# A change to a kernel

A Trainium2 kernel in Tile. Each change is traced through the code before it is run; then its result is given, and at the end why.

## The inputs

From the reference program:

~~~python
D_MODEL = 1024
BATCH = 1
SEQ = 256
DEPTH = 2
CTX_LEN = 256
GRID_W = 64
HEAD_DIM = 64
ROPE_BASE = 10000.0
EPS = 1e-6
BLOCK = 128
DIFF_HEADS = D_MODEL // (2 * HEAD_DIM)
DIFF_V_DIM = 2 * HEAD_DIM
HY_WIDTH = D_MODEL
HY_BANDS = 16
HY_EMB_DIM = 1 + 2 * HY_BANDS
HY_FF = 64
HY_FAST_DECAY = 0.3
HY_SLOW_DECAY = 1.5
HY_TARGET = 1e-2
SHORT_CONV = 3
SWA_Q_HEADS = D_MODEL // HEAD_DIM
SWA_KV_HEADS = 4
SWA_GROUP = SWA_Q_HEADS // SWA_KV_HEADS
WINDOW = 128
N_BRANCH = 3
N_EXPERTS = 16
D_EXPERT = 1024
CAPACITY_FACTOR = 2
IN_WIDTHS = (DIFF_HEADS * 2 * HEAD_DIM, DIFF_HEADS * 2 * HEAD_DIM, DIFF_HEADS * DIFF_V_DIM,
             3 * HY_WIDTH, SWA_Q_HEADS * HEAD_DIM, SWA_KV_HEADS * HEAD_DIM, SWA_KV_HEADS * HEAD_DIM,
             N_BRANCH * D_MODEL)
D_IN = sum(IN_WIDTHS)
kernel_name = "hybrid_diffattn_hyena_swa_ecmoe_dit"
_drawn_inputs = setup_inputs
def setup_inputs(seed: int = 0) -> dict:
    key = jax.random.key(seed)
    ks = jax.random.split(key, 28)
    D, L = D_MODEL, DEPTH
    def nrm(k, shape, s):
        return jax.random.normal(k, shape, jnp.float32) * s
    return {
        'x': nrm(ks[0], (BATCH, SEQ, D), 1.0),
        'c': nrm(ks[1], (BATCH, D), 1.0),
        'ctx': nrm(ks[2], (BATCH, CTX_LEN, D), 1.0),
        'c_ctx': nrm(ks[3], (D,), 1.0),
        'w_mod': nrm(ks[4], (L, D, 6 * D), 0.5 * D ** -0.5),
        'b_mod': nrm(ks[5], (L, 6 * D), 0.02),
        'norm1_g': 1.0 + nrm(ks[6], (L, D), 0.02),
        'norm2_g': 1.0 + nrm(ks[7], (L, D), 0.02),
        'w_in': nrm(ks[8], (L, D, D_IN), D ** -0.5),
        'diff_lambda': nrm(ks[9], (L, 4, HEAD_DIM), 0.1),
        'diff_subln_g': 1.0 + nrm(ks[10], (L, DIFF_V_DIM), 0.02),
        'hy_conv_w': nrm(ks[11], (L, SHORT_CONV, 3 * HY_WIDTH), SHORT_CONV ** -0.5),
        'hy_conv_b': nrm(ks[12], (L, 3 * HY_WIDTH), 0.02),
        'hy_ff_w1': nrm(ks[13], (L, HY_EMB_DIM, HY_FF), HY_EMB_DIM ** -0.5),
        'hy_ff_b1': nrm(ks[14], (L, HY_FF), 0.02),
        'hy_ff_w2': nrm(ks[15], (L, HY_FF, HY_FF), HY_FF ** -0.5),
        'hy_ff_b2': nrm(ks[16], (L, HY_FF), 0.02),
        'hy_ff_w3': nrm(ks[17], (L, HY_FF, 2 * HY_WIDTH), HY_FF ** -0.5),
        'hy_sin_freq': 1.0 + nrm(ks[18], (L, HY_FF), 0.02),
        'hy_bias': nrm(ks[19], (L, HY_WIDTH), 1.0),
        'swa_sink': nrm(ks[20], (L, SWA_Q_HEADS), 0.5),
        'w_branch': nrm(ks[21], (L, N_BRANCH, D, D), D ** -0.5),
        'w_out': nrm(ks[22], (L, D, D), D ** -0.5),
        'router_w': nrm(ks[23], (L, D, N_EXPERTS), D ** -0.5),
        'moe_w1': nrm(ks[24], (L, N_EXPERTS, D, D_EXPERT), D ** -0.5),
        'moe_w3': nrm(ks[25], (L, N_EXPERTS, D, D_EXPERT), D ** -0.5),
        'moe_w2': nrm(ks[26], (L, N_EXPERTS, D_EXPERT, D), D_EXPERT ** -0.5),
        'final_g': 1.0 + nrm(ks[27], (D,), 0.02),
    }
def setup_inputs(seed=0):
    import zlib
    import numpy as np
    out = dict(_drawn_inputs(seed))
    spreads = {}
    factors = {'norm1_g': 4.652,
     'norm2_g': 6.616,
     'diff_lambda': 6.986,
     'diff_subln_g': 64.0,
     'hy_conv_b': 4.914,
     'hy_ff_b1': 8.0,
     'hy_ff_b2': 8.0,
     'hy_sin_freq': 8.0,
     'swa_sink': 8.0,
     'final_g': 9.661}
    for name, (base, spread) in spreads.items():
        noise = np.random.default_rng([zlib.crc32(name.encode()), seed]).standard_normal(out[name].shape)
        drawn = base * np.exp(spread * noise) if base else spread * noise
        out[name] = __import__('jax').numpy.asarray(drawn.astype(out[name].dtype))
    for name, factor in factors.items():
        out[name] = (out[name] * factor).astype(out[name].dtype)
    return out
~~~

## The kernel

This version passes the check below. Parts that the changes do not touch are left out, as marked.

~~~python
import math
from collections import deque
from contextlib import ExitStack
import numpy as np
import concourse.bass as bass
import concourse.tile as tile
from concourse import mybir
from concourse._compat import with_exitstack
F32 = mybir.dt.float32
F32R = mybir.dt.float32r
BF = mybir.dt.bfloat16
I32 = mybir.dt.int32
AF = mybir.ActivationFunctionType
OP = mybir.AluOpType
AX = mybir.AxisListType
D = 1024
KT = 8
T = 256
L = 2
NE = 16
CAP = 32
HD = 64
NH = 8
EPS = 1e-6
WINDOW = 128
GRID_W = 64
D_IN = 10752
O_DQ, O_DK, O_DV, O_HY, O_SQ, O_SK, O_SV, O_GT = 0, 1024, 2048, 3072, 6144, 7168, 7424, 7680
MAGIC = 12582912.0
PI_IN = 3.1415925
SWAP = list(range(16, 32)) + list(range(16))
BUFS = {"a16": 9, "a4": 8, "a2": 8, "a1": 3, "t": 24}
# ... lines 33 to 54 left out
    fc, fs = np.cos(t[:, None] * w[None, :]), np.sin(t[:, None] * w[None, :])
    dft = np.stack([fc, fs, fc.T / 256.0, fs.T / 256.0])
    dft = dft.reshape(4, 2, 128, 256).transpose(2, 0, 1, 3).astype(f)
    tl = np.linspace(0.0, 1.0, T, dtype=f)[:, None]
    wl = (f(2.0 * math.pi) * np.arange(T, dtype=f)[:, None] / f(T)).astype(f)
    fb = np.linspace(1e-4, 15, 16, dtype=f)[None, :]
    a = (fb * wl).astype(np.float64)
    emb = np.concatenate([tl.astype(np.float64), np.cos(a), -np.sin(a)], axis=-1).T.astype(f)
# ... lines 63 to 66 left out
    def __init__(self):
        self.free = []
        self.owed = 0
    def grow(self, slab):
        for i in range(8):
            self.free.append((slab, i))
    def alloc(self, task=None):
        if task is not None:
            task.used += 1
            assert task.used <= task.need
            self.owed -= 1
        slab, i = self.free.pop(0)
        return Slot(self, task, slab, i)
class Slot:
    def __init__(self, arena, task, slab, i):
        self.arena, self.task, self.slab, self.i = arena, task, slab, i
        self.ap = slab[:, i, :]
    def v(self, *shape):
        n = int(np.prod(shape))
        ap = self.ap[:, 0:n]
        if len(shape) == 1:
            return ap
        names = "abcd"[:len(shape)]
        kw = {c: m for c, m in zip(names[1:], shape[1:])}
        return ap.rearrange(f"p ({' '.join(names)}) -> p {' '.join(names)}", **kw)
    def drop(self):
        self.arena.free.append((self.slab, self.i))
        if self.task is not None:
            self.task.used -= 1
            self.arena.owed += 1
class Task:
    def __init__(self, group, gen, need):
        self.group, self.need, self.used = group, need, 0
        self.ready = 0.0
        self.gen = gen(self)
class Background:
    def __init__(self, width=4, rate=0.8):
        self.wait, self.live = deque(), deque()
        self.width, self.rate = width, rate
        self.credit = 0.0
        self.now = 0.0
        self.arena = Arena()
    def add(self, group, gen, need=0):
        self.wait.append(Task(group, gen, need))
    def start(self):
        ar = self.arena
        while self.wait and len(self.live) < self.width and \
                len(ar.free) - ar.owed >= self.wait[0].need:
            t = self.wait.popleft()
            ar.owed += t.need
            t.ready = self.now
            self.live.append(t)
    def step(self, t):
        t0 = self.now
        try:
            t.ready = next(t.gen)
            t.ready = self.now + t.ready
        except StopIteration:
            assert t.used == 0
            self.arena.owed -= t.need
            self.live.remove(t)
        self.credit -= self.now - t0
    def force(self):
        self.start()
        self.step(min(self.live, key=lambda t: t.ready))
    def pump(self, ns):
        self.credit = min(self.credit + ns * self.rate, 3000.0)
        self.start()
        if self.credit > 0:
            for t in self.live:
                if t.ready <= self.now:
                    self.step(t)
                    break
    def idle(self, ns):
        end = self.now + ns
        while True:
            self.start()
            t = min(self.live, key=lambda t: t.ready, default=None)
            if t is None or t.ready > end:
                break
            self.now = max(self.now, t.ready)
            self.step(t)
        self.now = max(self.now, end)
        self.credit = 0.0
    def slot(self):
        while len(self.arena.free) - self.arena.owed < 1:
            self.force()
        return self.arena.alloc()
    def drain(self, group):
        while any(t.group == group for t in (*self.live, *self.wait)):
            self.force()
class Block:
    def __init__(self, srcs, hl, n, evac, pre=None):
        self.srcs, self.hl, self.n, self.evac, self.pre = srcs, hl, n, evac, pre
class Kernel:
    def __init__(self, ctx, tc, A, out, dbg=None, layers=L, stop=None):
        self.tc, self.nc, self.A, self.out, self.dbg = tc, tc.nc, A, out, dbg or {}
        self.layers, self.stop = layers, stop
        self.cnt = 0
        self.one = ctx.enter_context(tc.tile_pool(name="one", bufs=1))
        self.pool = ctx.enter_context(tc.tile_pool(name="rot", bufs=1))
        self.ps = ctx.enter_context(tc.tile_pool(name="ps", bufs=1, space=bass.MemoryType.PSUM))
        self.dram = ctx.enter_context(tc.tile_pool(name="scr", bufs=1, space=bass.MemoryType.DRAM))
# ... lines 170 to 172 left out
        self.flip = 0
        self.dft = None
    def sb(self, tag, shape, dt=F32, name="w"):
        self.cnt += 1
        return self.pool.tile(shape, dt, name=f"{name}_{self.cnt}", tag=tag, bufs=BUFS[tag])
    def keep(self, shape, dt=F32, name="k"):
        self.cnt += 1
        return self.one.tile(shape, dt, name=f"{name}_{self.cnt}")
    def bank(self, shape, tag="b"):
        self.cnt += 1
        return self.ps.tile(shape, F32, name=f"p_{self.cnt}", tag=tag, bufs={"b": 5, "d": 2, "m": 1}[tag])
    def tiny(self, n, dt=F32):
        return self.sb("t", [128, n], dt, "t")
    def mm(self, out, lhsT, rhs, start, stop, tiles=1):
        n = int(np.prod(out.shape[1:]))
        self.bg.now += max(56.0, n * (1.67 if lhsT.dtype == F32 else 0.42)) / tiles
        self.nc.tensor.matmul(out, lhsT=lhsT, rhs=rhs, start=start, stop=stop, skip_group_check=tiles > 1)
    def mm3(self, out, a, b, start, stop):
        (ah, al), (bh, bl) = a, b
        self.mm(out, ah, bh, start, False)
        self.mm(out, ah, bl, False, False)
        self.mm(out, al, bh, False, stop)
    def tr(self, out, in_):
        n = in_.shape[0]
        self.bg.now += 119.0
        self.nc.tensor.transpose(out, in_, self.ident[:n, :n])
    def acopy(self, out, in_, scale=1.0):
        self.nc.scalar.activation(out, in_, AF.Copy, scale=scale)
    def vcopy(self, out, in_):
        self.nc.vector.tensor_copy(out, in_)
    def copy(self, out, in_):
        self.flip ^= 1
        (self.acopy if self.flip else self.vcopy)(out, in_)
    def tt(self, out, a, b, op, eng=None):
        (eng or self.nc.vector).tensor_tensor(out=out, in0=a, in1=b, op=op)
    def stt(self, out, in0, scalar, in1, op0, op1):
        self.nc.vector.scalar_tensor_tensor(out=out, in0=in0, scalar=scalar, in1=in1, op0=op0, op1=op1)
    def ts(self, out, in0, s1, s2, op0, op1=None, eng=None):
        eng = eng or self.nc.vector
        if op1 is None:
            eng.tensor_scalar(out, in0, s1, None, op0=op0)
        else:
            eng.tensor_scalar(out, in0, s1, s2, op0=op0, op1=op1)
    def split(self, hi, lo, src, eng=None):
        self.acopy(hi, src)
        self.tt(lo, src, hi.bitcast(F32), OP.subtract, eng)
    def dump(self, name, ap):
        if name in self.dbg:
            self.nc.sync.dma_start(self.dbg[name], ap)
    def rsqrt(self, out, ssum, n, inv):
        nc = self.nc
        x = self.tiny(n)
        self.ts(x, ssum, inv, EPS, OP.mult, OP.add)
        sh = self.tiny(n, I32)
        self.ts(sh, x.bitcast(I32), 1, None, OP.logical_shift_right)
        yi = self.tiny(n, I32)
        self.ts(yi, sh, -1.0, 1597463007.0, OP.mult, OP.add)
        xh = self.tiny(n)
        self.ts(xh, x, -0.5, None, OP.mult)
        y = yi.bitcast(F32)
        for i in range(3):
            a = self.tiny(n)
            self.tt(a, y, y, OP.mult)
            self.tt(a, a, xh, OP.mult)
            o = out if i == 2 else self.tiny(n)
            self.stt(o, a, 1.5, y, OP.add, OP.mult)
            y = o
    def setup(self, bl):
        nc, A = self.nc, self.A
        sync, pool = nc.sync.dma_start, nc.gpsimd.dma_start
        self.cst = self.keep([128, 672], name="cst")
        sync(self.cst, A["cst"])
        self.ident = self.cst[:, 0:128]
        self.ropec = self.cst[:, 128:384]
        self.ropes = self.cst[:, 384:640]
        self.iota1 = self.cst[:, 640:672]
        xt = self.sb("a16", [128, 4, D], name="xtok")
        for i in range(4):
            sync(xt[:, i, :], A["x" if i < 2 else "ctx"][0, i % 2 * 128:(i % 2 + 1) * 128, :])
        cc = self.sb("a2", [16, 128], name="cc")
        sync(cc[0:8], A["c"].rearrange("b (k p) -> (b k) p", p=128))
        sync(cc[8:16], A["c_ctx"].rearrange("(k p) -> k p", p=128))
        hyr = self.sb("a1", [6, 64], name="hyr")
        for j, n in enumerate(("hy_sin_freq", "hy_ff_b1", "hy_ff_b2")):
            sync(hyr[2 * j:2 * j + 2], A[n])
        self.modc = [self.keep([128, 6, KT, 2], name=f"mod{l}") for l in range(L)]
        self.mod_raw = {}
        wm = []
        for i in range(4):
            t = self.sb("a16", [128, 2, 2 * D], name="wm0")
            if i == 3:
                self.load_block(bl[0])
            sync(t, A["w_mod"][0].rearrange("(k p) n -> p k n", p=128)[:, 2 * i:2 * i + 2, 0:2 * D])
            wm += [t[:, 0], t[:, 1]]
            if i == 0:
# ... lines 268 to 270 left out
            if i == 1:
                ra, rb = self.sb("a2", [128, 128], name="ra"), self.sb("a2", [128, 128], name="rb")
                r = 0
                at = {}
                for n in ("norm1_g", "norm2_g", "hy_bias", "hy_conv_b", "diff_subln_g"):
                    v = A[n].rearrange("l (k p) -> (l k) p", p=128)
                    sync(ra[r:r + v.shape[0]], v)
                    at[n] = r
                    r += v.shape[0]
                at["final_g"] = r
                sync(ra[r:r + 8], A["final_g"].rearrange("(k p) -> k p", p=128))
                sync(rb[0:96], A["b_mod"].rearrange("l (k p) -> (l k) p", p=128))
        for b in bl[1:3]:
            self.load_block(b)
        self.ones = self.keep([128, 128], name="ones")
        nc.vector.memset(self.ones, 1.0)
        self.onesb = self.keep([128, 128], BF, name="onesb")
        nc.vector.memset(self.onesb, 1.0)
        self.sc = self.keep([128, KT, 32], name="sc")
        nc.vector.memset(self.sc, 0.0)
        p = self.bank([128, 16])
        self.tr(p, cc)
        cT, th = self.tiny(16), self.tiny(16)
        self.vcopy(cT, p)
        nc.scalar.activation(th, cT, AF.Tanh, scale=0.5)
        self.stt(cT, th, 1.0, cT, OP.add, OP.mult)
        for s in range(2):
            self.ts(self.sc[:, :, s], cT[:, s * 8:(s + 1) * 8], 0.5, None, OP.mult)
        xT = self.sb("a16", [128, KT, 512], name="xT")
        self.xT = xT
        pss = self.bank([128, 4], "m")
        sq = {}
        for k in range(KT + 2):
            if k < KT:
                p = self.bank([128, 512], "d" if k % 3 == 2 else "b")
                for i in range(4):
                    self.tr(p[:, i * 128:(i + 1) * 128], xt[:, i, k * 128:(k + 1) * 128])
                self.copy(xT[:, k, :], p)
                sq[k] = self.sb("a2", [128, 512], name="sq")
                nc.scalar.activation(sq[k], xT[:, k, :], AF.Square)
            if k >= 2:
                self.ss_add(pss, sq.pop(k - 2), k - 2, 4)
        p = self.bank([128, 8])
        self.tr(p[0:64, 0:6], hyr)
        self.vcopy(self.hyc, p[0:64, 0:6])
        rinv = self.tiny(4)
        self.rsqrt(rinv, pss, 4, 1.0 / D)
        rbc = self.bcast_rows(rinv, 4)
        self.spill = self.dram.tile([128, KT, 512], F32, name="spill")
        sync(self.spill, xT)
        q = self.keep([128, 202 + 144], name="prm")
        p = self.bank([128, 202])
        self.tr(p[:, 0:106], ra[0:106])
        self.tr(p[:, 106:202], rb[0:96])
        self.vcopy(q[:, 0:202], p)
        self.prm = []
        for l in range(L):
            def at8(n, c=8):
                return q[:, at[n] + l * c:at[n] + (l + 1) * c]
            self.prm.append(dict(bmod=q[:, 106 + 48 * l:154 + 48 * l], n1=at8("norm1_g"), n2=at8("norm2_g"),
                                 hyb=at8("hy_bias"), cb=at8("hy_conv_b", 24), subg=at8("diff_subln_g", 1),
                                 fin=q[:, at["final_g"]:at["final_g"] + 8],
                                 cw=q[:, 202 + 72 * l:274 + 72 * l].rearrange("p (j k) -> p j k", j=3)))
        acc = [self.bank([128, 256], "d") for _ in range(2)]
        self.bg.idle(3000.0)
        for k in range(KT):
            for v in range(2):
                for c in range(4):
                    self.mm(acc[v][c * 32:(c + 1) * 32, :], self.sc[:, k, :], wm[k][:, v * D + c * 256:v * D + (c + 1) * 256],
                            k == 0, k == KT - 1, 4)
            self.bg.idle(2000.0)
            if k == 5:
                self.split_block(bl[0])
        for v in (1, 0):
            self.mod_out(0, v, acc[v])
        self.mod_G(0, 1)
        self.split_block(bl[1])
        self.make_h(rbc, 0)
        self.split_block(bl[2])
        self.tri = self.keep([128, 128], BF, name="tri")
        self.mask = self.keep([128, 2, 256], BF, name="mask")
        self.identb = self.keep([128, 128], BF, name="identb")
        self.sink = self.keep([128, 32], name="sink")
        self.nsink = self.keep([128, 32], name="nsink")
        self.wr = self.keep([128, L, KT, NE], name="wr")
        self.nlam = self.keep([128, L], name="nlam")
        self.gsub = self.keep([128, L], name="gsub")
        self.bg.add("setup", lambda task: self.late(q))
    def late(self, q):
        nc, A = self.nc, self.A
        dma = nc.sync.dma_start
        rc = [self.sb("a2", [128, 128], name="rc") for _ in range(2)]
        for l in range(L):
            dma(rc[l][0:72], A["hy_conv_w"][l].rearrange("j (k p) -> (j k) p", p=128))
        lamr = self.sb("a2", [128, 512], name="lamr")
        dma(lamr, A["diff_lambda"].rearrange("l a d -> (l a d)").partition_broadcast(128))
        dma(self.sink, A["swa_sink"].rearrange("l h -> (l h)").partition_broadcast(128))
        dma(self.wr.rearrange("p l k e -> p (l k) e"), A["router_w"].rearrange("l (k p) e -> p (l k) e", p=128))
        st2 = [self.sb("a2", [128, 320], name="st2") for _ in range(2)]
        for i in range(2):
            dma(st2[i], A["cst2"][:, i * 320:(i + 1) * 320])
        yield 4000.0
        self.ts(self.nsink, self.sink, -1.0, None, OP.mult)
        m = self.mask.rearrange("p a b -> p (a b)")
        self.vcopy(self.tri, st2[0][:, 0:128])
        self.vcopy(m[:, 0:192], st2[0][:, 128:320])
        self.vcopy(m[:, 192:512], st2[1])
        self.vcopy(self.identb, self.ident)
        p = self.bank([128, 144])
        for l in range(L):
            self.tr(p[:, 72 * l:72 * l + 72], rc[l][0:72])
        self.vcopy(q[:, 202:346], p)
        lv = lamr.rearrange("p (l a d) -> p l a d", l=L, a=4)
        pr = self.sb("a2", [128, L, 2, 64], name="pr")
        self.tt(pr, lv[:, :, 0:4:2, :], lv[:, :, 1:4:2, :], OP.mult)
        sm = self.tiny(4)
        nc.vector.reduce_sum(sm.rearrange("p (l a) -> p l a", l=L), pr, axis=AX.X)
        ex = self.tiny(4)
        nc.scalar.activation(ex, sm, AF.Exp)
        for l in range(L):
            li = 0.8 - 0.6 * math.exp(-0.3 * l)
            self.stt(self.nlam[:, l:l + 1], ex[:, 2 * l + 1:2 * l + 2], -li, ex[:, 2 * l:2 * l + 1], OP.add, OP.subtract)
            self.ts(self.gsub[:, l:l + 1], self.prm[l]["subg"], 1.0 - li, None, OP.mult)
        yield 0.0
    def ss_add(self, pss, sq, k, nt):
        for i in range(nt):
            self.mm(pss[:, i:i + 1], sq[:, i * 128:(i + 1) * 128], self.ones[:, 0:1], k == 0 and i == 0,
                    k == KT - 1 and i == nt - 1)
    def bcast_rows(self, r, nt):
        p = self.bank([128, nt * 128], "m")
        for i in range(nt):
            dg = self.sb("a1", [128, 128], name="dg")
            self.ts(dg, self.ident, r[:, i:i + 1], None, OP.mult)
            self.mm(p[:, i * 128:(i + 1) * 128], self.ones, dg, True, True)
        return p
    def mod_load(self, l, v, k):
        t = self.sb("a4", [128, D], name="wm")
        self.nc.sync.dma_start(t, self.A["w_mod"][l, k * 128:(k + 1) * 128, v * D:(v + 1) * D])
        self.mod_raw[l, v, k] = t
# ... lines 410 to 423 left out
    def mod_out(self, l, v, acc):
        m = self.sb("a1", [128, 256], name="mrow")
        self.vcopy(m, acc)
        p = self.bank([128, 2, 4, 32])
        for i in range(2):
            self.tr(p[:, i].rearrange("p c j -> p (c j)"), m[:, i * 128:(i + 1) * 128])
        o = self.modc[l][:, v].rearrange("p (c i) s -> p c i s", i=2)
        b = self.prm[l]["bmod"][:, v * 8:(v + 1) * 8].rearrange("p (c i) -> p c i", i=2)
        for i in range(2):
            self.tt(o[:, :, i, :], p[:, i, :, 0:2], b[:, :, i, None].to_broadcast([128, 4, 2]), OP.add)
    def mod_G(self, l, v):
        g = self.prm[l]["n1" if v == 1 else "n2"]
        m = self.modc[l][:, v]
        self.stt(m, m, 1.0, g[:, :, None].to_broadcast([128, KT, 2]), OP.add, OP.mult)
    def mod_rest(self):
        vs = [(0, 2), (0, 3), (0, 4), (0, 5), (1, 0), (1, 1), (1, 2), (1, 3), (1, 4), (1, 5)]
        self.mod_load(0, 2, 0)
        yield 3000.0
        for i, (l, v) in enumerate(vs):
            yield from self.mod_vec(l, v, vs[i + 1] if i < len(vs) - 1 else None)
            if v in (1, 4):
                self.mod_G(l, v)
            if (l, v) == (0, 4):
                self.router_prep(0)
            if (l, v) == (1, 4):
                self.router_prep(1)
    def router_prep(self, l):
        if l == 0:
            self.gw, self.cr = {}, {}
        ns = 2 if l < L - 1 else 1
        gw = self.keep([128, ns, KT, NE], name="gw")
        cr = self.keep([128, ns, NE], name="cr")
        p = self.bank([128, ns, NE])
        for s in range(ns):
            self.tt(gw[:, s], self.wr[:, l], self.modc[l][:, 4, :, s:s + 1].to_broadcast([128, KT, NE]), OP.mult)
            for k in range(KT):
                sh = self.sb("a1", [128, 128], name="shb")
                self.ts(sh, self.ones, self.modc[l][:, 3, k, s:s + 1], None, OP.mult)
                self.mm(p[:, s], sh, self.wr[:, l, k, :], k == 0, k == KT - 1)
        self.vcopy(cr, p)
        self.gw[l], self.cr[l] = gw, cr
    def dft_consts(self):
        t = self.sb("a16", [128, 2, 4, 2, 256], F32R, name="dfth")
        for j in range(2):
            raw = self.sb("a4", [128, 2, 2, 256], name="dftr")
            self.nc.sync.dma_start(raw, self.A["dft"][:, 2 * j:2 * j + 2])
            self.split(t[:, 0, 2 * j:2 * j + 2], t[:, 1, 2 * j:2 * j + 2], raw)
        self.dft = [(t[:, 0, j], t[:, 1, j]) for j in range(4)]
    def sin_layer(self, p, l, j, a, n, z):
        f, b = self.hyc[:, l:l + 1], self.hyc[:, 2 * j + l:2 * j + l + 1]
        self.ts(a, p, b, f, OP.add, OP.mult)
        self.ts(n, a, 1.0 / (2.0 * math.pi), MAGIC, OP.mult, OP.add)
        self.ts(n, n, MAGIC, None, OP.subtract)
        c1 = 6.28125
        c2 = float((np.array(2 * math.pi - c1, np.float32).view(np.uint32) & np.uint32(0xFFFFF000)).view(np.float32))
        c3 = 2 * math.pi - c1 - c2
        for c in (c1, c2, c3):
            self.stt(a, n, -c, a, OP.mult, OP.add)
        self.ts(a, a, PI_IN, -PI_IN, OP.min, OP.max)
        self.nc.scalar.activation(z, a, AF.Sin)
    def filter(self, l):
        nc, A = self.nc, self.A
        fs = self.sb("a16", [128, 8, 512], name="fs")
        hs_ = fs.rearrange("p a (b c) -> p (a b) c", b=2)
        def part(i):
            return fs[:, i, :].rearrange("p (a c) -> p a c", a=2)
        emb = hs_[0:33, 10]
        w12 = hs_[0:64, 15, 0:128].rearrange("p (a c) -> p a c", a=2)
        arg, rnd, z = hs_[0:64, 12], hs_[0:64, 13], hs_[0:64, 14]
        W = 256
        w3, dec = part(0)[0:64], part(1)
        def load(c0):
            nc.sync.dma_start(w3, A["hy_ff_w3"][l].rearrange("f (d c) -> f d c", d=2)[:, :, c0:c0 + W])
            nc.sync.dma_start(dec, A["dec"].rearrange("(a p) c -> p a c", p=128)[:, :, c0:c0 + W])
        nc.sync.dma_start(emb, A["emb"])
        nc.sync.dma_start(w12[0:33, 0], A["hy_ff_w1"][l])
        nc.sync.dma_start(w12[:, 1], A["hy_ff_w2"][l])
        load(0)
        if self.dft is None:
            self.dft_consts()
        yield 3000.0
        p = self.bank([128, 256])
        self.mm(p[0:64], w12[0:33, 0], emb, True, True)
        self.sin_layer(p[0:64], l, 1, arg, rnd, z)
        yield 7000.0
        p = self.bank([128, 256])
        self.mm(p[0:64], w12[:, 1], z, True, True)
        self.sin_layer(p[0:64], l, 2, arg, rnd, z)
        yield 7000.0
        K = self.sb("a16", [128, 2, 2, D], name="K")
        for hf in range(D // W):
            c0 = hf * W
            h = [part(2), part(3)]
            for tt in range(2):
                for d in range(2):
                    p = self.bank([128, W])
                    self.mm(p, z[:, tt * 128:(tt + 1) * 128], w3[:, d, :], True, True)
                    self.tt(h[d][:, tt, :], p, dec[:, tt, :], OP.mult)
                yield 3000.0
            pn = self.bank([128, W])
            for i, (d, tt) in enumerate(((0, 0), (0, 1), (1, 0), (1, 1))):
                ab = hs_[:, 12 if i % 2 else 15]
                nc.scalar.activation(ab, h[d][:, tt, :], AF.Abs)
                self.mm(pn, self.ones, ab, i == 0, i == 3)
                if i % 2:
                    yield 2000.0
            rn = hs_[:, 13]
            if c0 + W < D:
                load(c0 + W)
            self.ts(rn, pn, EPS, None, OP.add)
            nc.vector.reciprocal(rn, rn)
            for j, op in enumerate((OP.add, OP.subtract)):
                hs = part(4 + j)
                if j == 0:
                    nc.vector.memset(h[1][0:1, 0, :], 0.0)
                self.tt(hs, h[0], h[1], op)
                hh = self.sb("a2", [128, 2, W], F32R, name="hh")
                hl = self.sb("a2", [128, 2, W], F32R, name="hl")
                self.split(hh, hl, hs)
                yield 3000.0
                dh, dl = self.dft[j]
                for ft in range(2):
                    p = self.bank([128, W])
# ... lines 547 to 552 left out
    def make_h(self, rb, l, nt=512):
        hi = self.sb("a16", [128, KT, nt], F32R, name="hhi")
        lo = self.sb("a16", [128, KT, nt], F32R, name="hlo")
        m = self.modc[l]
        for k in range(KT):
            x = self.sb("a2", [128, nt], name="hx")
            for s in range(2):
                z = slice(s * 256, s * 256 + 256)
                sh, g = m[:, 0, k, s:s + 1], m[:, 1, k, s:s + 1]
                self.stt(x[:, z], self.xT[:, k, z], g, rb[:, z], OP.mult, OP.mult)
                self.nc.scalar.activation(hi[:, k, z], x[:, z], AF.Identity, bias=sh)
            for s in range(2):
                z = slice(s * 256, s * 256 + 256)
                self.stt(lo[:, k, z], x[:, z], m[:, 0, k, s:s + 1], hi[:, k, z].bitcast(F32), OP.add, OP.subtract)
        self.h = (hi, lo)
    def load_block(self, b):
        b.raw = self.sb("a4", [128, KT, 128], name="wraw")
        for (p, k, c), src in b.srcs:
            self.nc.sync.dma_start(b.raw[p, k, c], src)
    def split_block(self, b):
        b.wh = self.sb("a4", [128, KT, 128], F32R, name="wh")
        b.wl = self.sb("a4", [128, KT, 128], F32R, name="wl")
        self.split(b.wh, b.wl, b.raw, self.nc.gpsimd)
        b.raw = None
    def prefetch(self, bl, depth=3):
        for b in bl[:depth]:
            self.load_block(b)
    def run_blocks(self, bl, ahead=2, first=3):
        nl = ns = first
        for j, b in enumerate(bl):
            while ns < min(max(j + ahead, first + (j > 0)), len(bl)):
                self.split_block(bl[ns])
                ns += 1
            while nl < len(bl) and nl - ns < (3 if j else 1):
                self.load_block(bl[nl])
                nl += 1
            if j < first:
                if j == 0:
                    for c in bl[:first]:
                        if c.pre:
                            c.pre()
                    hi, lo = b.hl()
                    ps = [self.bank([128, c.n], "d" if i < 2 else "b") for i, c in enumerate(bl[:first])]
                    for k in range(KT):
                        for c, p in zip(bl, ps):
                            self.mm3(p, (c.wh[:, k], c.wl[:, k]), (hi[:, k, 0:c.n], lo[:, k, 0:c.n]), k == 0, k == KT - 1)
                b.evac(ps[j])
                continue
            if b.pre:
                b.pre()
            hi, lo = b.hl()
            p = self.bank([128, b.n], "d")
            for k in range(KT):
                t0 = self.bg.now
                self.mm3(p, (b.wh[:, k], b.wl[:, k]), (hi[:, k, 0:b.n], lo[:, k, 0:b.n]), k == 0, k == KT - 1)
                if k < KT - 1:
                    self.bg.pump(self.bg.now - t0)
            b.evac(p)
            self.bg.pump(self.bg.now - t0)
    def rope(self, raw, n=256):
        v = raw[:, 0:n]
        sh = self.sb("a1", [128, n], name="sh")
        self.nc.vector.stream_shuffle(sh, v, mask=SWAP)
        self.tt(sh, sh, self.ropes, OP.mult, self.nc.gpsimd)
        self.tt(v, v, self.ropec, OP.mult)
        self.tt(v, v, sh, OP.add)
    def turn(self, w, task):
        n = w.n
        p = self.bank([128, n, 128])
        for i in range(n):
            self.tr(p[:, i], w.ap[:, i * 128:(i + 1) * 128])
        w.drop()
        o = self.bg.arena.alloc(task)
        o.n = n
        self.copy(o.v(n, 128), p)
        return o
    def diff_task(self, l, h, q, k, vr, nq):
        return lambda task: self.diff_gen(task, l, h, q, k, vr, nq)
# ... lines 631 to 641 left out
        y = self.sb("a2", [128, nq, 128], name="yd")
# ... lines 643 to 664 left out
        def pv(t, w):
            n, wt = w.n, w.v(w.n, 128)
            p = self.bank([128, 128])
            for i in range(n):
                self.mm(p, wt[:, i], vt[:, 4 - n + i], i == 0, i == n - 1)
            w.drop()
            self.vcopy(y[:, t], p)
            jk = self.sb("a1", [128, 128], name="jk")
            nc.scalar.activation(jk, y[:, t], AF.Square, accum_out=ss[:, t:t + 1])
# ... lines 674 to 707 left out
    def swa_task(self, l, g, m, q, k, t, last):
        return lambda task: self.swa_gen(task, l, g, m, q, k, t, last)
    def swa_gen(self, task, l, g, m, q, k, t, last):
# ... lines 711 to 713 left out
        W = []
# ... lines 715 to 754 left out
    def conv(self, l, p, ci, ns):
        w, b = self.prm[l]["cw"], self.prm[l]["cb"]
        pv = p.rearrange("p (s t) -> p s t", s=ns)
        sl = self.bg.slot()
        u = sl.v(ns, 256)
        self.nc.scalar.activation(u, pv, AF.Identity, bias=b[:, ci:ci + 1], scale=w[:, 1, ci:ci + 1])
        self.stt(u[:, :, 1:], pv[:, :, :-1], w[:, 0, ci:ci + 1], u[:, :, 1:], OP.mult, OP.add)
        self.stt(u[:, :, :-1], pv[:, :, 1:], w[:, 2, ci:ci + 1], u[:, :, :-1], OP.mult, OP.add)
        return sl
    def hyena_task(self, l, c, u3, ns):
        return lambda task: self.hyena_gen(task, l, c, u3, ns)
    def hyena_gen(self, task, l, c, u3, ns):
# ... lines 767 to 773 left out
        for tt in range(2):
            for s in range(ns):
                self.tr(p[:, tt, s], uv[:, s, tt * 128:(tt + 1) * 128])
        uh = self.sb("a2", [128, 2, ns * 128], F32R, name="uh")
        ul = self.sb("a2", [128, 2, ns * 128], F32R, name="ul")
# ... lines 779 to 782 left out
        U = []
# ... lines 784 to 791 left out
        K = self.K[l]
# ... lines 793 to 800 left out
            yh = self.sb("a2", [128, 2, ns, 128], F32R, name="yh")
            yl = self.sb("a2", [128, 2, ns, 128], F32R, name="yl")
# ... lines 803 to 822 left out
        nc, A = self.nc, self.A
# ... lines 824 to 827 left out
        bl = []
        win = A["w_in"][l]
        st = {}
        def H():
            return self.h
        def add(srcs, hl, n, evac, pre=None):
            bl.append(Block(srcs, hl, n, evac, pre))
        def cols(w, c0, n=128):
            return [((slice(0, 128), slice(0, KT), slice(0, n)), w.rearrange("(k p) n -> p k n", p=128)[:, :, c0:c0 + n])]
        def newY(b):
            def f():
                if full:
                    self.Y[l, b] = self.sb("a16", [128, KT, nt], name="Y")
                elif b == 1:
                    self.Y[l, b] = self.pair[:, 1]
                else:
                    self.pair = self.sb("a16", [128, 2, KT, nt], name="Y")
                    self.Y[l, b] = self.pair[:, 0]
            return f
        def ev_q(key, n, scale):
            def f(p):
                r = self.bg.slot()
                self.acopy(r.ap[:, 0:n], p, scale=scale)
                self.rope(r.ap)
                st[key] = r
            return f
        def pre_hy():
            self.bg.drain("filter")
            newY(1)()
        def pre_diff():
            newY(0)()
            for _ in range(2):
                self.bg.arena.grow(self.sb("a16", [128, 8, 512], name="arena"))
        def hyena_in():
            for c in range(KT):
                for j in range(3):
                    def ev_c(p, c=c, j=j):
                        st["u", j] = self.conv(l, p, j * 8 + c, ns)
                        if j == 2:
                            self.bg.add("hy", self.hyena_task(l, c, [st.pop(("u", i)) for i in range(3)], ns), 4)
                    add(cols(win, O_HY + j * D + c * 128), H, nt, ev_c, pre_hy if c == 0 and j == 0 else None)
        def diff_in():
            for h in range(NH):
                def ev_v(p, h=h):
                    vr = self.bg.slot()
                    self.acopy(vr.ap, p)
                    self.bg.add("diff", self.diff_task(l, h, st.pop("q"), st.pop("k"), vr, nq), 4)
                add(cols(win, O_DQ + h * 128), H, nt, ev_q("q", nt, 0.125), pre_diff if h == 0 else None)
                add(cols(win, O_DK + h * 128), H, 512, ev_q("k", 512, 1.0))
                add(cols(win, O_DV + h * 128), H, 512, ev_v)
# ... lines 878 to 893 left out
                def ev_g(p):
                    g = self.bg.slot()
                    nc.scalar.activation(g.ap[:, 0:nt], p, AF.Tanh, scale=0.5)
                    st["g"] = g
                def ev_b(p, j=j):
                    sl = st.pop("g")
                    g = sl.ap[:, 0:nt]
                    if first and j == 0:
                        self.merged = self.sb("a16", [128, KT, nt], name="merged") if full else self.pair[:, 1]
                    o = self.merged[:, j]
                    if first:
                        self.stt(o, g, 1.0, p, OP.add, OP.mult)
                    else:
                        self.stt(g, g, 1.0, p, OP.add, OP.mult)
                        self.tt(o, o, g, OP.add, nc.gpsimd)
                    sl.drop()
# ... lines 910 to 920 left out
                def ev_sv(p, j=j):
                    if j == 0:
                        self.svt = [self.sb("a2", [128, 4, 128], name="svt") for _ in range(2)]
                    vr = self.bg.slot()
                    self.acopy(vr.ap, p)
                    q = self.bank([128, 4, 128])
                    for i in range(4):
                        self.tr(q[:, i], vr.ap[:, i * 128:(i + 1) * 128])
                    vr.drop()
                    self.vcopy(self.svt[j], q)
                add(cols(win, O_SV + j * 128), H, 512, ev_sv)
            for g in range(2):
                def ev_sk(p, g=g):
                    r = self.sb("a2", [128, 512], name="sk")
                    self.acopy(r, p)
                    self.rope(r)
                    st["sk", g] = r
                add(cols(win, O_SK + g * 128), H, 512, ev_sk, newY(2) if g == 0 else None)
                for m in range(4):
                    def ev_s(p, g=g, m=m):
                        ev_q("sq", nt, 0.125)(p)
                        q = st.pop("sq")
                        for t in range(nq):
                            self.bg.add("swa", self.swa_task(l, g, m, q, st["sk", g], t, t == nq - 1), 2)
# ... lines 945 to 970 left out
            def ev_o(p, j=j):
                for s in range(ns):
                    sl = slice(s * 256, s * 256 + 256)
                    self.stt(self.xT[:, j, sl], p[:, sl], self.modc[l][:, 2, j, s:s + 1], self.xT[:, j, sl], OP.mult, OP.add)
                self.bg.add("post", lambda task, j=j: self.post(l, j, ns))
            add(cols(A["w_out"][l], j * 128), lambda: self.mg, nt, ev_o, pre_out if j == 0 else None)
        return bl
    def post(self, l, k, ns):
        sq = self.sb("a2", [128, ns * 256], name="sq")
        self.nc.scalar.activation(sq, self.xT[:, k, 0:ns * 256], AF.Square)
        yield 2500.0
        for s in range(ns):
            self.mm(self.plg[32 * s:32 * s + NE], self.gw[l][:, s, k], self.xT[:, k, s * 256:(s + 1) * 256],
                    k == 0, k == KT - 1, ns + 1)
        n = 2 * ns
        for i in range(n):
            self.mm(self.pss[:, i:i + 1], sq[:, i * 128:(i + 1) * 128], self.ones[:, 0:1], k == 0 and i == 0,
                    k == KT - 1 and i == n - 1)
        yield 0.0
    def moe(self, l):
        nc, A = self.nc, self.A
        nq = 4 if l < L - 1 else 2
        ns = nq // 2
        M = 32 * ns
        NC = 128 // M
        N = D // NC
# ... lines 997 to 1005 left out
        def fill(room):
            while len(self.mw) < min(len(chunks), self.mused + room):
                t = self.sb("a16", [128, 4, D], name="mw")
                nc.sync.dma_start(t, chunks[len(self.mw)])
                self.mw.append(t)
        def body():
# ... lines 1012 to 1040 left out
            def xrow():
                t, hf = todo.pop(0)
                p = self.bank([128, 4, 128])
                for k in range(4):
                    self.tr(p[:, k], xT[:, hf * 4 + k, t * 128:(t + 1) * 128])
                pf = p.rearrange("p a b -> p (a b)")
                o = slice(hf * 512, hf * 512 + 512)
                f = self.sb("a2", [128, 512], name="xf")
                self.acopy(f, pf, scale=r[:, t:t + 1])
                self.split(xr[0][:, t, o], xr[1][:, t, o], f, nc.gpsimd)
# ... lines 1051 to 1082 left out
            S = [self.sb("a4", [128, 2, 512], F32R, name="S") for _ in range(ns)]
            xg, sgt, yS = {}, {}, {}
            def select(g):
                for s in range(ns):
                    for i in range(2):
                        o = S[s][:, i, g * 128:(g + 1) * 128].rearrange("p (e c) -> p e c", e=4)
                        self.tt(o, self.iota1[:, None, :].to_broadcast([128, 4, CAP]),
                                mt[:, i, s * NE + g * 4:s * NE + g * 4 + 4, None].to_broadcast([128, 4, CAP]), OP.is_equal)
            def gather(g):
                xg[g] = [self.sb("a4", [128, 4, 4, M], name="xg") for _ in range(2)]
# ... lines 1093 to 1110 left out
            def back(g):
                p = self.bank([128, nq, 128])
                for s in range(ns):
                    for i in range(2):
                        sg = self.sb("a1", [128, 4, CAP], name="sg")
                        self.tt(sg, S[s][:, i, g * 128:(g + 1) * 128].bitcast(F32).rearrange("p (e c) -> p e c", e=4),
                                aff[:, i, s, g * 4:g * 4 + 4, None].to_broadcast([128, 4, CAP]), OP.mult)
                        self.tr(p[:, s * 2 + i], sg.rearrange("p e c -> p (e c)"))
                sgt[g] = self.sb("a2", [128, nq, 128], name="sgt")
                self.vcopy(sgt[g], p)
            def prod(out, st, ws):
                for k in range(KT):
                    t0 = self.bg.now
                    w = ws[k // 4]
                    for c in range(NC):
                        self.mm(out[c * M:(c + 1) * M, :], st(k), w[:, k % 4, c * N:(c + 1) * N], k == 0, k == KT - 1, NC)
                    if k % 4 == 3:
                        self.mused += 1
                        fill(room)
                    self.bg.pump((self.bg.now - t0) * 0.25)
# ... lines 1131 to 1133 left out
                    yS[g] = [self.sb("a4", [128, D], name="yS") for _ in range(ns)]
# ... lines 1135 to 1138 left out
                s1 = self.sb("a2", [128, N], name="s1")
# ... lines 1140 to 1147 left out
                aT = self.sb("a2", [128, nf, 128], name="aT")
# ... lines 1149 to 1165 left out
                        sq[k] = self.sb("a2", [128, nq * 128], name="sq")
# ... lines 1167 to 1178 left out
            for e in range(NE):
# ... lines 1180 to 1191 left out
                if e == NE - 2:
                    self.bg.drain("filter")
        return fill, body
    def norm_next(self):
        r = self.tiny(4)
        self.rsqrt(r, self.pss, 4, 1.0 / D)
        return self.bcast_rows(r, 4)
    def final(self):
        nc = self.nc
        r = self.tiny(2)
        self.rsqrt(r, self.pss[:, 0:2], 2, 1.0 / D)
        for k in range(KT):
            v = self.xT[:, k, 0:256]
            self.acopy(v, v, scale=self.prm[0]["fin"][:, k:k + 1])
        for t in range(2):
            for hf in range(2):
                p = self.bank([128, 512])
                for k in range(4):
                    self.tr(p[:, k * 128:(k + 1) * 128], self.xT[:, hf * 4 + k, t * 128:(t + 1) * 128])
                o = self.sb("a2", [128, 512], name="o")
                if hf:
                    self.acopy(o, p, scale=r[:, t:t + 1])
                else:
                    self.ts(o, p, r[:, t:t + 1], None, OP.mult)
                nc.sync.dma_start(self.out[0, t * 128:(t + 1) * 128, hf * 512:(hf + 1) * 512], o)
    def run(self):
        self.mod_raw = {}
        bl = self.mixer(0)
        self.setup(bl)
        self.bg.add("mod", lambda task: self.mod_rest())
        for l in range(L):
            fill, body = self.moe(l)
            last = bl[-KT]
            ev = last.evac
            def first(p, ev=ev, fill=fill):
                ev(p)
                fill(4)
            last.evac = first
            self.run_blocks(bl)
            body()
            if l < L - 1:
                bl = self.mixer(l + 1)
                self.prefetch(bl)
                for b in bl[:2]:
                    self.split_block(b)
                self.make_h(self.norm_next(), l + 1)
                self.split_block(bl[2])
        self.final()
@with_exitstack
def backbone(ctx, tc, A, out):
    Kernel(ctx, tc, A, out).run()
_INS = ["x", "c", "ctx", "c_ctx", "w_mod", "b_mod", "norm1_g", "norm2_g", "w_in", "diff_lambda", "diff_subln_g",
        "hy_conv_w", "hy_conv_b", "hy_ff_w1", "hy_ff_b1", "hy_ff_w2", "hy_ff_b2", "hy_ff_w3", "hy_sin_freq",
        "hy_bias", "swa_sink", "w_branch", "w_out", "router_w", "moe_w1", "moe_w3", "moe_w2", "final_g"]
def kernel(**inputs):
    import concourse.bacc as bacc
    from concourse.bass_utils import run_bass_kernel_spmd
    nc = bacc.Bacc("TRN2", target_bir_lowering=False, num_devices=1)
    arrays, A = {}, {}
    for name, a in [(n, inputs[n]) for n in _INS] + list(constants().items()):
        a = np.ascontiguousarray(a)
        arrays[f"in_{name}_dram"] = a
        A[name] = nc.dram_tensor(f"in_{name}_dram", a.shape, mybir.dt.from_np(a.dtype), kind="ExternalInput").ap()
    out = nc.dram_tensor("out_0_dram", (1, T, D), F32, kind="ExternalOutput").ap()
    with tile.TileContext(nc) as tc:
        backbone(tc, A, out)
    r = run_bass_kernel_spmd(nc, [arrays], core_ids=[0])
    return r.results[0]["out_0_dram"]
~~~

## The check

Each version is built for the chip and then run in the instruction-level simulator with its race detector on. The run must end, and the outputs must be finite and agree with the reference within bounds. A version can fail by a data race, a semaphore race, a deadlock, NaN or inf, wrong values, a read of memory that it has not written, or a refusal by the build. The simulator fills memory that was never written with NaN and refuses most reads of bytes that still belong to an earlier tile. Tile gives a tile its slot at its first write; tiles of one tag take their slots in the order in which the code first writes them, while other ready work may be reordered; a deadlock over slots is found when the kernel is built.

## Change 1, to the kernel above

~~~diff
--- before.py
+++ after.py
@@ -298,26 +298,22 @@
             self.ts(self.sc[:, :, s], cT[:, s * 8:(s + 1) * 8], 0.5, None, OP.mult)
         xT = self.sb("a16", [128, KT, 512], name="xT")
         self.xT = xT
-        pss = self.bank([128, 4], "m")
-        sq = {}
-        for k in range(KT + 2):
-            if k < KT:
-                p = self.bank([128, 512], "d" if k % 3 == 2 else "b")
-                for i in range(4):
-                    self.tr(p[:, i * 128:(i + 1) * 128], xt[:, i, k * 128:(k + 1) * 128])
-                self.copy(xT[:, k, :], p)
-                sq[k] = self.sb("a2", [128, 512], name="sq")
-                nc.scalar.activation(sq[k], xT[:, k, :], AF.Square)
-            if k >= 2:
-                self.ss_add(pss, sq.pop(k - 2), k - 2, 4)
+        ssum = self.tiny(4)
+        for i in range(4):
+            sq = self.sb("a4", [128, D], name="sq")
+            nc.scalar.activation(sq, xt[:, i, :], AF.Square, accum_out=ssum[:, i:i + 1])
+        for k in range(KT):
+            p = self.bank([128, 512], "d" if k % 3 == 2 else "b")
+            for i in range(4):
+                self.tr(p[:, i * 128:(i + 1) * 128], xt[:, i, k * 128:(k + 1) * 128])
+            self.copy(xT[:, k, :], p)
         p = self.bank([128, 8])
         self.tr(p[0:64, 0:6], hyr)
         self.vcopy(self.hyc, p[0:64, 0:6])
         rinv = self.tiny(4)
-        self.rsqrt(rinv, pss, 4, 1.0 / D)
+        self.rsqrt(rinv, ssum, 4, 1.0 / D)
         rbc = self.bcast_rows(rinv, 4)
         self.spill = self.dram.tile([128, KT, 512], F32, name="spill")
-        sync(self.spill, xT)
         q = self.keep([128, 202 + 144], name="prm")
         p = self.bank([128, 202])
         self.tr(p[:, 0:106], ra[0:106])
@@ -339,14 +335,14 @@
                     self.mm(acc[v][c * 32:(c + 1) * 32, :], self.sc[:, k, :], wm[k][:, v * D + c * 256:v * D + (c + 1) * 256],
                             k == 0, k == KT - 1, 4)
             self.bg.idle(2000.0)
-            if k == 5:
+            if k == 4:
                 self.split_block(bl[0])
         for v in (1, 0):
             self.mod_out(0, v, acc[v])
         self.mod_G(0, 1)
         self.split_block(bl[1])
+        self.split_block(bl[2], nc.vector)
         self.make_h(rbc, 0)
-        self.split_block(bl[2])
         self.tri = self.keep([128, 128], BF, name="tri")
         self.mask = self.keep([128, 2, 256], BF, name="mask")
         self.identb = self.keep([128, 128], BF, name="identb")
@@ -359,6 +355,7 @@
     def late(self, q):
         nc, A = self.nc, self.A
         dma = nc.sync.dma_start
+        dma(self.spill, self.xT)
         rc = [self.sb("a2", [128, 128], name="rc") for _ in range(2)]
         for l in range(L):
             dma(rc[l][0:72], A["hy_conv_w"][l].rearrange("j (k p) -> (j k) p", p=128))
@@ -462,12 +459,15 @@
                 self.mm(p[:, s], sh, self.wr[:, l, k, :], k == 0, k == KT - 1)
         self.vcopy(cr, p)
         self.gw[l], self.cr[l] = gw, cr
-    def dft_consts(self):
+    def dft_load(self, fs):
+        raw = [fs[:, 2 + 2 * j:4 + 2 * j, :].rearrange("p a (b c) -> p a b c", b=2) for j in range(2)]
+        for j in range(2):
+            self.nc.sync.dma_start(raw[j], self.A["dft"][:, 2 * j:2 * j + 2])
+        return raw
+    def dft_split(self, raw):
         t = self.sb("a16", [128, 2, 4, 2, 256], F32R, name="dfth")
         for j in range(2):
-            raw = self.sb("a4", [128, 2, 2, 256], name="dftr")
-            self.nc.sync.dma_start(raw, self.A["dft"][:, 2 * j:2 * j + 2])
-            self.split(t[:, 0, 2 * j:2 * j + 2], t[:, 1, 2 * j:2 * j + 2], raw)
+            self.split(t[:, 0, 2 * j:2 * j + 2], t[:, 1, 2 * j:2 * j + 2], raw[j], self.nc.gpsimd)
         self.dft = [(t[:, 0, j], t[:, 1, j]) for j in range(4)]
     def sin_layer(self, p, l, j, a, n, z):
         f, b = self.hyc[:, l:l + 1], self.hyc[:, 2 * j + l:2 * j + l + 1]
@@ -487,7 +487,7 @@
         hs_ = fs.rearrange("p a (b c) -> p (a b) c", b=2)
         def part(i):
             return fs[:, i, :].rearrange("p (a c) -> p a c", a=2)
-        emb = hs_[0:33, 10]
+        emb = hs_[0:33, 14]
         w12 = hs_[0:64, 15, 0:128].rearrange("p (a c) -> p a c", a=2)
         arg, rnd, z = hs_[0:64, 12], hs_[0:64, 13], hs_[0:64, 14]
         W = 256
@@ -499,9 +499,8 @@
         nc.sync.dma_start(w12[0:33, 0], A["hy_ff_w1"][l])
         nc.sync.dma_start(w12[:, 1], A["hy_ff_w2"][l])
         load(0)
-        if self.dft is None:
-            self.dft_consts()
-        yield 3000.0
+        raw = self.dft_load(fs)
+        yield 20000.0 if l == 0 else 4000.0
         p = self.bank([128, 256])
         self.mm(p[0:64], w12[0:33, 0], emb, True, True)
         self.sin_layer(p[0:64], l, 1, arg, rnd, z)
@@ -510,6 +509,7 @@
         self.mm(p[0:64], w12[:, 1], z, True, True)
         self.sin_layer(p[0:64], l, 2, arg, rnd, z)
         yield 7000.0
+        self.dft_split(raw)
         K = self.sb("a16", [128, 2, 2, D], name="K")
         for hf in range(D // W):
             c0 = hf * W
@@ -563,16 +563,21 @@
                 self.nc.scalar.activation(hi[:, k, z], x[:, z], AF.Identity, bias=sh)
             for s in range(2):
                 z = slice(s * 256, s * 256 + 256)
-                self.stt(lo[:, k, z], x[:, z], m[:, 0, k, s:s + 1], hi[:, k, z].bitcast(F32), OP.add, OP.subtract)
+                sh, hf = m[:, 0, k, s:s + 1], hi[:, k, z].bitcast(F32)
+                if k % 2:
+                    self.ts(x[:, z], x[:, z], sh, None, OP.add, eng=self.nc.gpsimd)
+                    self.tt(lo[:, k, z], x[:, z], hf, OP.subtract, self.nc.gpsimd)
+                else:
+                    self.stt(lo[:, k, z], x[:, z], sh, hf, OP.add, OP.subtract)
         self.h = (hi, lo)
     def load_block(self, b):
         b.raw = self.sb("a4", [128, KT, 128], name="wraw")
         for (p, k, c), src in b.srcs:
             self.nc.sync.dma_start(b.raw[p, k, c], src)
-    def split_block(self, b):
+    def split_block(self, b, eng=None):
         b.wh = self.sb("a4", [128, KT, 128], F32R, name="wh")
         b.wl = self.sb("a4", [128, KT, 128], F32R, name="wl")
-        self.split(b.wh, b.wl, b.raw, self.nc.gpsimd)
+        self.split(b.wh, b.wl, b.raw, eng or self.nc.gpsimd)
         b.raw = None
     def prefetch(self, bl, depth=3):
         for b in bl[:depth]:
@@ -1232,10 +1237,9 @@
             if l < L - 1:
                 bl = self.mixer(l + 1)
                 self.prefetch(bl)
-                for b in bl[:2]:
+                for b in bl[:3]:
                     self.split_block(b)
                 self.make_h(self.norm_next(), l + 1)
-                self.split_block(bl[2])
         self.final()
 @with_exitstack
 def backbone(ctx, tc, A, out):
~~~

### Trace

1. The hunks in order:
   - `setup`: `pss` and its `ss_add` matmuls go. `ssum` (tag "t") and four `sq` tiles (tag "a4", 4 KiB) arrive, filled by ACT `Square` with `accum_out`. `sync(self.spill, xT)` leaves.
   - `setup`: `split_block(bl[0])` moves from k == 5 to k == 4. `split_block(bl[2], nc.vector)` moves ahead of `make_h`.
   - `late`: `dma(self.spill, self.xT)` is added.
   - `dft_consts` becomes `dft_load` (raw in `fs` parts 2 to 5) and `dft_split` (tag "a16", subtract on GpSimd).
   - `filter`: `emb` moves from `hs_` 10 to 14. The load and the split now run without the `self.dft is None` test, and the first yield is longer.
   - `make_h`: odd k forms `lo` on GpSimd, with `x` updated in place.
   - `split_block` gains `eng`. `run` splits three blocks before `make_h`.

2. Is `ssum` the same quantity as `pss`? `xt[:, i, :]` holds tokens 128i to 128i+127 on partitions and 1024 features along the free dimension. The accumulator output sums the fp32 results along the free dimension, as the Trainium skill's ScalarE table page states. Column i is therefore the sum of squares of token block i, which `ss_add` put in `pss[:, i:i+1]`. Columns 0 to 3 are written for i = 0..3 before `rsqrt` reads `ssum` with n = 4. The printed `pv` uses the same `accum_out=ss[:, t:t+1]` form. `rsqrt` now reads SBUF, which is legal for VectorE. The values match up to rounding.

3. Do the "a4" slots (8) run out in `setup`? First writes go raw0, raw1, raw2, then sq0..sq3, which makes 7. No instruction reads the `sq` tiles, so each is released after its own write. At k == 4, wh0 takes an eighth slot and wl0 one left by a `sq`. Live then are raw0..2, wh0 and wl0, which is 5, and 4 once raw0 goes. Block 1 peaks at 6 and ends at 5; block 2 peaks at 7 and ends at 6. `dftr` no longer takes slots here. Closed: no cycle.

4. Layer 1 in `run`: three raws, then pairs. Counts are 3, 5, 4, 6, 5, 7, 6. The old order reached the same peak of 7, with `make_h` (no "a4" tile) before the third split. Nothing between the two positions takes or returns an "a4" slot. Closed.

5. Does the `fs` overlay collide? `fs` is [128, 8, 512], and `hs_` index 2a+b is half b of part a. `raw[0]` covers parts 2 and 3, `raw[1]` parts 4 and 5. `w3` and `dec` are parts 0 and 1. `arg` and `rnd` are 12 and 13 (part 6), `z` is 14 and `w12` is 15 (part 7). The old `emb` at 10 sat in part 5 and would have been hit by `raw[1]`; the move to 14 avoids that.

6. `emb` now shares bytes with `z`. The first matmul reads `emb` (33 partitions), and `sin_layer` then writes `z` over 64 partitions from `p`. The write depends on the matmul through `p` and follows it on the same tile, so the tracked write-after-read holds. The second matmul reads all 64 rows after that write, and the later `h` matmuls read the second layer's `z`. `sin_layer` keeps intermediate values in `arg` and `rnd`, so `z` as an operand of `p` is not clobbered early.

7. Are the raw tables read before parts 2 to 5 are reused? `dft_split(raw)` stands before the `hf` loop, whose first writes to `h` (parts 2, 3) and `hs` (4, 5) come later on the same tile. Overlap tracking orders ACT and GpSimd reads before those VectorE writes. Shapes: `raw[j]` is [128, 2, 2, 256]; `dft` is (128, 4, 2, 256), and its slice 2j:2j+2 matches. `self.dft` is set before `dh, dl = self.dft[j]`.

8. Does the second `dfth` overfill "a16" (9)? Layer 0 near the start of `run_blocks`: xT, fs, hhi, hlo, Y, two arena slabs, dfth and K make 9 even if xT is still held, so the count fits. For layer 1 the old `dfth` loses its last reader when layer 0's hyena work ends. For layer 1 a new one takes its place alongside `fs` and `K`. The live total at `K` is not above the previous one, given that layer 0's hyena tasks finish before the merge that feeds `moe`. Part of `hyena_gen` and the place that adds the filter task are left out, so that point rests on `pre_hy` and the data flow.

9. Spill: does `late` still see the right xT? `self.xT` is set in `setup`, and `make_h` only reads it. `late` is queued at the end of `setup`, and its first step executes the DMA before any yield. The first `pump` in `run_blocks` starts it within width 4. `ev_o`, which rewrites `xT`, belongs to the last KT blocks, far later. The lines that reload from `spill` (`pre_out`) are left out. A DRAM tile's write and later read are ordered by Tile. The xT slot stays held until that DMA, which step 8 already counted.

10. The 20000 ns yield: the filter's first step comes in `idle(0.0)`, ahead of `idle(3000.0)`. Eight trips of about 855 + 2000 ns follow, so it resumes around the fifth trip. It needs `hyc`, written earlier by `vcopy`, and one "b" bank that `sin_layer` empties. The banks held by `acc` are "d" and separate. Closed.

11. `make_h` on odd k: `hi` is ACT Identity of `x + sh`. GpSimd then writes `x + sh` over `x[:, z]` and subtracts `hi`. The overwrite crosses engines after ACT's read; Tile tracks it. The second GpSimd instruction reads the same partitions the first wrote, so no other core's output is involved, and Tile orders it too. All operands are SBUF, as the Trainium skill requires of GpSimd by barring PSUM. `sh` is a [128, 1] column of `modc`. The value equals the `stt` form. The Python names `sh` and `hf` are rebound inside each s trip, so no stale half is used.

12. `split_block(bl[2], nc.vector)`: VectorE subtracts two SBUF tiles, both starting at partition 0, so the different-quadrant hazard does not arise. Layer 1's calls default to GpSimd.

13. PSUM: with `pss` gone, tag "m" (one buffer) first goes to `bcast_rows`. The transpose loop still alternates "b" and "d", and `acc` takes "d" after those copies. Nothing reads the removed `pss`; `norm_next` and `post` use `self.pss`, set elsewhere.

14. Weighing: no fault was found. The riskiest new access is the `fs` overlay holding the raw DFT tables. It closes at `self.dft_split(raw)` standing before the `hf` loop, with `emb = hs_[0:33, 14]` moved clear. The remaining doubt is "a16" pressure from a second `dfth` and the longer-held xT, where some lines are left out. The forecast is a pass.

Verdict before the run: it passes the check (chance of passing: 85 in 100).

### Result

The version passed the check.

## Why change 1 passed

A near version was refused by the build:

~~~text
ValueError: I-364: Engine Pool is invalid for TensorScalarPtr instruction. Must be DVE. A scalar_tensor_tensor runs only on the Vector engine (DVE), and the compiler refuses the program. Use nc.vector.scalar_tensor_tensor
  line 1221, in run: self.setup(bl)
  line 346, in setup: self.make_h(rbc, 0)
  line 566, in make_h: self.stt(lo[:, k, z], x[:, z], m[:, 0, k, s:s + 1], hi[:, k, z].bitcast(F32), OP.add, OP.subtract,
  line 209, in stt: (eng or self.nc.vector).scalar_tensor_tensor(out=out, in0=in0, scalar=scalar, in1=in1, op0=op0, op1=op1)
~~~

From that version to this one (the hunks that bear on the fault; 5 others are left out):

~~~diff
--- before.py
+++ after.py
@@ -206,6 +206,6 @@
     def tt(self, out, a, b, op, eng=None):
         (eng or self.nc.vector).tensor_tensor(out=out, in0=a, in1=b, op=op)
-    def stt(self, out, in0, scalar, in1, op0, op1, eng=None):
-        (eng or self.nc.vector).scalar_tensor_tensor(out=out, in0=in0, scalar=scalar, in1=in1, op0=op0, op1=op1)
+    def stt(self, out, in0, scalar, in1, op0, op1):
+        self.nc.vector.scalar_tensor_tensor(out=out, in0=in0, scalar=scalar, in1=in1, op0=op0, op1=op1)
     def ts(self, out, in0, s1, s2, op0, op1=None, eng=None):
         eng = eng or self.nc.vector
@@ -564,6 +564,10 @@
             for s in range(2):
                 z = slice(s * 256, s * 256 + 256)
-                self.stt(lo[:, k, z], x[:, z], m[:, 0, k, s:s + 1], hi[:, k, z].bitcast(F32), OP.add, OP.subtract,
-                         self.nc.gpsimd if k % 2 else None)
+                sh, hf = m[:, 0, k, s:s + 1], hi[:, k, z].bitcast(F32)
+                if k % 2:
+                    self.ts(x[:, z], x[:, z], sh, None, OP.add, eng=self.nc.gpsimd)
+                    self.tt(lo[:, k, z], x[:, z], hf, OP.subtract, self.nc.gpsimd)
+                else:
+                    self.stt(lo[:, k, z], x[:, z], sh, hf, OP.add, OP.subtract)
         self.h = (hi, lo)
     def load_block(self, b):
~~~

The place most easily broken is the odd-k branch of `make_h`, which moves the `lo` calculation to GpSimd. The near version did this by handing `self.nc.gpsimd if k % 2 else None` to `stt`. The build stopped there with "Engine Pool is invalid for TensorScalarPtr instruction. Must be DVE" and the words "A scalar_tensor_tensor runs only on the Vector engine". That rule comes from the message.

This version takes the engine argument out of `stt`, which now always calls `self.nc.vector.scalar_tensor_tensor`. The odd branch uses two separate instructions: `self.ts(x[:, z], x[:, z], sh, None, OP.add, eng=self.nc.gpsimd)` and `self.tt(lo[:, k, z], x[:, z], hf, OP.subtract, self.nc.gpsimd)`. The build accepted both, the `[128, 1]` scalar column included.

The result is still (x + sh) - hi. `x` is overwritten only after ACT's Identity has read it, and the second instruction reads what the first wrote. Tile tracks both dependences. All operands lie in SBUF, so the PSUM bar on GpSimd is met. Even k keeps `stt` on VectorE. The refusal is a build result, so the near version's other lines were not run.

On a chip. No chip run of this version is shown, and a pass in the simulator leaves that open.

The trace in hindsight. The forecast was right. Step 11 comes nearest to what decided it: it traced the two GpSimd instructions, their order after ACT's read and the equality with `stt`. It tested legality by memory alone and did not ask which instructions GpSimd accepts, which is the point the near version failed on. Step 14 ranked the `fs` overlay as riskiest; the near run gives no evidence on that. Steps 8, 9 and 13 rested partly on left-out lines: `hyena_gen`, `pre_out`, and where `self.pss` is set. The pass settles those doubts for the simulator: the second `dfth` fits "a16", the late spill gives right values, and the `emb` and `z` overlay holds.

To carry over. When elementwise work is moved from VectorE to GpSimd, check that the instruction itself is accepted there, not just that its operands are in SBUF: `scalar_tensor_tensor` was refused, while a `tensor_scalar` followed by a `tensor_tensor` built and passed.
